# A change to a kernel

A Trainium2 kernel in Tile. Each change is traced through the code before it is run; then its result is given, and at the end why.

## The inputs

From the reference program:

~~~python
D_MODEL = 1024
BATCH = 1
SEQ = 1024
DEPTH = 2
DEC_BATCH = 8
DEC_SEQ = 1
PAST_LEN = 8192
PAGE_SIZE = 128
N_MIXERS = 2
N_RET_LAYERS = (DEPTH + 1) // 2
N_MLP_LAYERS = DEPTH // 2
RET_HEADS = 4
RET_DK = D_MODEL // RET_HEADS
RET_DV = 2 * RET_DK
RET_QKW = RET_HEADS * RET_DK
RET_VW = RET_HEADS * RET_DV
RET_CHUNK = 128
ROPE_BASE = 10000.0
MLP_WIDTH = 2 * D_MODEL
MLP_GROUPS = 8
MLP_GW = MLP_WIDTH // MLP_GROUPS
MLP_CHUNK = 128
ALPHA = (2 * DEPTH) ** 0.25
BETA = (8 * DEPTH) ** -0.25
LN_EPS = 1e-5
kernel_name = 'retnet_gmlp_interleaved_step'
_first_inputs = setup_inputs
_narrow_inputs = setup_inputs
~~~

The reference program's inputs, by name, type and shape:

~~~text
x_prompt: float32 [1, 1024, 1024]
x_sample: float32 [8, 1, 1024]
state_ret: float32 [1, 8, 4, 256, 512]
ln_gain: float32 [2, 1024]
ln_bias: float32 [2, 1024]
w_in_ret: float32 [1, 1024, 6144]
gn_gain_ret: float32 [1, 2048]
w_out_ret: float32 [1, 2048, 1024]
w_in_mlp: float32 [1, 1024, 6144]
ln_gain_mlp: float32 [1, 2048]
ln_bias_mlp: float32 [1, 2048]
w_spatial: float32 [1, 8, 128, 128]
b_spatial: float32 [1, 8, 128]
w_out_mlp: float32 [1, 2048, 1024]
~~~

## The kernel

This version passes the check below. Parts that the changes do not touch are left out, as marked.

~~~python
import math
from contextlib import ExitStack
import numpy as np
import concourse.bass as bass
import concourse.tile as tile
from concourse import mybir
from concourse._compat import with_exitstack
from concourse.masks import make_identity
F32 = mybir.dt.float32
F32R = mybir.dt.float32r
AF = mybir.ActivationFunctionType
ALU = mybir.AluOpType
PSUM = bass.MemoryType.PSUM
DRAM = bass.MemoryType.DRAM
D = 1024
SEQ = 1024
NB = 8
T = SEQ + NB
H = 4
DV = 512
KT = 8
TB = SEQ // 128
CH = 256
NCH = SEQ // CH
GR = 8
MW = 2048
PAST = 8192
ALPHA = 4.0 ** 0.25
EPS = 1e-5
CW = 344
# ... lines 31 to 33 left out
def retnet_gmlp_step(ctx: ExitStack, tc: tile.TileContext, a, o):
    nc = tc.nc
    act, dve, pool, pe, sp = nc.scalar, nc.vector, nc.gpsimd, nc.tensor, nc.sync
    ctx.enter_context(tc.manual_schedule())
    const = ctx.enter_context(tc.tile_pool(name="const", bufs=1))
    xp = ctx.enter_context(tc.tile_pool(name="xp", bufs=2))
    big = ctx.enter_context(tc.tile_pool(name="big", bufs=NSLOT))
    small = ctx.enter_context(tc.tile_pool(name="small", bufs=2))
    psp = ctx.enter_context(tc.tile_pool(name="psp", bufs=8, space=PSUM))
    dram = ctx.enter_context(tc.tile_pool(name="dram", bufs=1, space=DRAM))
    def S(name, shape=(128, T), dt=F32):
        return big.tile(list(shape), dt, tag="s", name=name)
    def PS(name):
        return psp.tile([128, 512], F32, tag="ps", name=name)
    def f(ap):
        return ap.bitcast(F32)
    def mm(out, lhs, rhs, start, stop):
        pe.matmul(out, lhs, rhs, start=start, stop=stop)
# ... lines 52 to 55 left out
    ident = const.tile([128, 128], F32, name="ident")
# ... lines 57 to 65 left out
    xd = const.tile([128, KT, 16], F32R, name="xd")
    yd = const.tile([128, 16, 16], F32R, name="yd")
    gd = const.tile([128, 16, NB], F32, name="gd")
    kd_dec = const.tile([128, H, 2, NB], F32, name="kd_dec")
# ... lines 70 to 73 left out
    qk_s = [dram.tile([128, 4, SEQ], F32, name=f"qk_s{h}") for h in range(H)]
    v_s = [dram.tile([128, TB, DV], F32, name=f"v_s{h}") for h in range(H)]
    g_s = [dram.tile([128, 4, SEQ], F32, name=f"g_s{h}") for h in range(H)]
    vd_s = [dram.tile([NB, DV], F32, name=f"vd_s{h}") for h in range(H)]
    x1_s = dram.tile([TB, 128, D], F32, name="x1_s")
    x1d_s = dram.tile([NB, D], F32, name="x1d_s")
    gv_s = [dram.tile([128, TB, 256], F32, name=f"gv_s{g}") for g in range(GR)]
    y_s = [dram.tile([128, 4, SEQ], F32, name=f"y_s{q}") for q in range(4)]
    raw, W = {}, {}
    NP = a["w"].shape[0]
    def wload(p):
        if p >= NP or p in raw:
# ... lines 86 to 120 stand in the diff
        hh, ll = W[p][half]
        return hh[:, k * cols:(k + 1) * cols], ll[:, k * cols:(k + 1) * cols]
    def fm_piece(p, xh, xl, evac, kt_outer=False, per_group=None):
        def one(ps, kt, blk, c):
            wh, wl = wk(p, kt, 4, 256)
            wh, wl = wh[:, blk * 128:blk * 128 + 128], wl[:, blk * 128:blk * 128 + 128]
            sl = slice(c * CW, (c + 1) * CW)
            mm3(ps[:, :CW], wh, wl, xh[:, kt, sl], xl[:, kt, sl], kt == 0, kt == KT - 1)
        if kt_outer:
            pss = {(c, b): PS(f"fm{p}_{c}_{b}") for c in range(3) for b in range(2)}
# ... lines 131 to 149 left out
    def tm_piece(p, xh, xl, xdec, evac, evac_dec, order=None, hook=None):
# ... lines 151 to 160 left out
        ps = PS(f"tmd{p}")
        for kt in range(KT):
            wh, wl = wk(p, kt, 4, 256)
# ... lines 164 to 166 left out
    def dec_fold(ps, n, name):
        t16 = small.tile([16, 512], F32, tag="t16", bufs=1, name=f"t16{name}")
        t8 = small.tile([NB, 512], F32, tag="t8", bufs=1, name=f"t8{name}")
        r8 = small.tile([NB, 512], F32, tag="r8", bufs=1, name=f"r8{name}")
        act.copy(t16[:, :n], ps[:16, :n])
        sp.dma_start(t8[:, :n], t16[8:16, :n])
        dve.tensor_tensor(r8[:, :n], t16[:8, :n], t8[:, :n], ALU.add)
        return r8
    def rstd_of(var, eps, np_, n, name):
        t = small.tile([128, 8], F32, tag="rs_t", name=f"rst{name}")
        r = small.tile([128, 8], F32, tag="rs_r", name=f"rsr{name}")
        if isinstance(eps, float):
            dve.tensor_scalar(t[:np_, :n], var, eps, None, ALU.add)
        else:
            dve.tensor_tensor(t[:np_, :n], var, eps, ALU.add)
        pool.tensor_tensor(r[:np_, :n], t[:np_, :n], mhalf[:np_, :n], ALU.pow)
# ... lines 183 to 214 stand in the diff
    def rotary(p, h, is_k):
        st = {}
        def evac(c, p1, p2):
            if c == 0:
                st["o"] = (S(f"ro{p}_0"), S(f"ro{p}_1"))
            o1, o2 = st["o"]
            tmp = S(f"rt{p}_{c}", (128, 2, CW))
            sl = slice(c * CW, (c + 1) * CW)
            dve.tensor_tensor(o1[:, sl], p1[:, :CW], cos[:, sl], ALU.mult)
            dve.tensor_tensor(tmp[:, 1], p1[:, :CW], sin[:, sl], ALU.mult)
            dve.tensor_tensor(tmp[:, 0], p2[:, :CW], sin[:, sl], ALU.mult)
            dve.tensor_tensor(o2[:, sl], p2[:, :CW], cos[:, sl], ALU.mult)
            pool.tensor_tensor(o1[:, sl], o1[:, sl], tmp[:, 0], ALU.subtract)
# ... lines 228 to 242 stand in the diff
        def evac(i, ps):
            if i % 4 == 0:
                st["t"] = S(f"v{p}_{i}", (128, 4, 256))
            t = st["t"]
            act.activation(t[:, i % 4, :], ps[:, :256], AF.Copy, scale=gneg[:, 2 * h + i % 2:2 * h + i % 2 + 1])
            if i % 4 == 3:
                sp.dma_start(v_s[h][:, i - 3:i + 1, part * 256:(part + 1) * 256], t)
        def dec(ps):
            r = dec_fold(ps, 256, f"v{p}")
            sp.dma_start(vd_s[h][:, part * 256:(part + 1) * 256], r[:, :256])
        return evac, dec
    def g_evac(p, h, part):
        st = {}
        def evac(c, p1, p2):
            if c == 0:
                st["t"] = (S(f"g{p}_0"), S(f"g{p}_1"))
            sl = slice(c * CW, (c + 1) * CW)
            for b, ps in enumerate((p1, p2)):
                t = st["t"][b]
                act.activation(t[:, sl], ps[:, :CW], AF.Silu)
                if c == 2:
# ... lines 264 to 303 stand in the diff
        y = small.tile([128, 4, NB], F32, tag="ydf", name=f"ydf{h}")
        for e in range(4):
            eb = 4 * h + e
# ... lines 307 to 354 stand in the diff
        if n >= NS:
            return
        h, c = divmod(n, NCH)
        r = R[n]
        r["qk"] = S(f"qk{n}", (128, 4, CH))
        r["v"] = S(f"vv{n}", (128, 2, DV))
        r["g"] = S(f"gg{n}", (128, 4, CH))
        sp.dma_start(r["qk"], qk_s[h][:, :, c * CH:(c + 1) * CH])
        sp.dma_start(r["v"], v_s[h][:, 2 * c:2 * c + 2, :])
        sp.dma_start(r["g"], g_s[h][:, :, c * CH:(c + 1) * CH])
    def r_split(n):
        if n >= NS:
            return
        r = R[n]
        for k in ("qk", "v"):
            hh = S(f"{k}h{n}", (128, 1024), F32R)
            ll = S(f"{k}l{n}", (128, 1024), F32R)
            src = r[k].rearrange("p a b -> p (a b)")
            act.copy(hh, src)
            pool.tensor_tensor(ll, src, f(hh), ALU.subtract)
            r[k + "h"], r[k + "l"] = hh, ll
    def r_pre(n):
# ... lines 377 to 379 left out
        ps = PS(f"kt{n}")
        for jb in range(2):
            for d in range(2):
                pe.transpose(ps[:, jb * 256 + d * 128:jb * 256 + (d + 1) * 128],
                             r["qk"][:, 2 + d, jb * 128:(jb + 1) * 128], ident)
        kd = S(f"kd{n}", (128, 2, 512), F32R)
        act.copy(kd[:, 0, :], ps)
        dve.tensor_tensor(kd[:, 1, :], ps, f(kd[:, 0, :]), ALU.subtract)
        r["kd"] = kd
        sc = PS(f"sc{n}")
        hh, ll = r["qkh"], r["qkl"]
        for jb in range(2):
            for d in range(2):
                ks = slice((2 + d) * CH + jb * 128, (2 + d) * CH + (jb + 1) * 128)
# ... lines 394 to 400 stand in the diff
        r["p"] = phl
    Tst = {}
    def r_state(n):
        h, c = divmod(n, NCH)
        r = R[n]
        kd, vh, vl = r["kd"], r["vh"], r["vl"]
        g256 = GAMMA[h] ** CH
        pss = []
        for d in range(2):
            ps = PS(f"st{n}_{d}")
# ... lines 411 to 422 left out
        if c < NCH - 1:
            sh = S(f"sh{n}", (128, 2, DV), F32R)
            sl = S(f"sl{n}", (128, 2, DV), F32R)
# ... lines 426 to 432 left out
    def r_inner(n):
        r = R[n]
        c = n % NCH
        r["o"] = [PS(f"o{n}_{ib}") for ib in range(2)]
        phl, vh, vl = r["p"], r["vh"], r["vl"]
        for ib in range(2):
            for jb in range(ib + 1):
                cs = slice(jb * CH + ib * 128, jb * CH + (ib + 1) * 128)
                vs = slice(jb * DV, (jb + 1) * DV)
                mm3(r["o"][ib], phl[:, 0, cs], phl[:, 1, cs], vh[:, vs], vl[:, vs], jb == 0, c == 0 and jb == ib)
    def r_cross(n):
        r = R[n]
        if n % NCH == 0:
            return
        sh, sl = r["s"]
        for ib in range(2):
            for d in range(2):
                qs = slice(d * CH + ib * 128, d * CH + (ib + 1) * 128)
                mm3(r["o"][ib], r["qkh"][:, qs], r["qkl"][:, qs], sh[:, d, :], sl[:, d, :], False, d == 1)
    def r_norm(n):
        h, c = divmod(n, NCH)
        r = R[n]
        st = small.tile([128, 2, 6], F32, tag="st", name=f"st{n}")
        mv = small.tile([128, 2, 2], F32, tag="mv", name=f"mv{n}")
        for ib in range(2):
            dve.bn_stats(st[:, ib, :], r["o"][ib])
            dve.bn_aggr(mv[:, ib, :], st[:, ib, :])
        rs = rstd_of(mv[:, :, 1], epsg[:, 2 * h:2 * h + 2], 128, 2, f"n{n}")
        nb = small.tile([128, 2], F32, tag="nb", name=f"nb{n}")
        dve.scalar_tensor_tensor(nb, mv[:, :, 0], -1.0, rs[:, 0:2], ALU.mult, ALU.mult)
        on = S(f"on{n}", (128, 2, DV))
        for ib in range(2):
            act.activation(on[:, ib, :], r["o"][ib], AF.Identity, bias=nb[:, ib:ib + 1], scale=rs[:, ib:ib + 1])
        r["on"] = on
    def r_y(n):
# ... lines 468 to 470 left out
        r = R[n]
        on = r["on"]
        for ep in range(2):
            ps = PS(f"y{n}_{ep}")
            for e in range(2):
                for ib in range(2):
                    pe.transpose(ps[:, e * CH + ib * 128:e * CH + (ib + 1) * 128],
                                 on[:, ib, (2 * ep + e) * 128:(2 * ep + e + 1) * 128], ident)
            for e in range(2):
                eb = 4 * h + 2 * ep + e
# ... lines 481 to 592 stand in the diff
                pe.transpose(ps[:, k * 128:(k + 1) * 128], t[:, (half * 4 + k) * 128:(half * 4 + k + 1) * 128], ident)
            sl = slice(tb * 128, (tb + 1) * 128)
            k4 = slice(half * 4, half * 4 + 4)
# ... lines 596 to 615 stand in the diff
        if tb == 4:
            wload(33)
        if tb >= 4:
# ... lines 619 to 625 stand in the diff
        def evac(i, ps):
            if i % 4 == 0:
                st["t"] = S(f"gv{g}_{i}", (128, 4, 256))
            t = st["t"]
            act.activation(t[:, i % 4, :], ps[:, :256], AF.Gelu)
            dve.bn_stats(vst[:, i, g, :], t[:, i % 4, :])
            if i % 4 == 3:
                sp.dma_start(gv_s[g][:, i - 3:i + 1, :], t)
        def dec(ps):
            r = dec_fold(ps, 256, f"gv{g}")
            act.activation(vd[g // 4][:, (g % 4) * 256:(g % 4 + 1) * 256], r[:, :256], AF.Gelu)
        return evac, dec
    p = 32
    for g in range(GR):
        ev, dec = gv_evac(g)
# ... lines 641 to 647 stand in the diff
    for tb in range(TB):
# ... lines 649 to 675 stand in the diff
        act.copy(mdT[:, 8 * i:8 * i + 8, :], ps[:, :8 * NB].rearrange("p (k t) -> p k t", k=8))
    y1d = const.tile([128, 16, 16], F32R, name="y1d")
    G = [dict() for _ in range(GR + 2)]
    def s_load(g):
        if g >= GR:
            return
        G[g]["v"] = []
        for half in range(2):
            t = S(f"lv{g}_{half}", (128, 4, 256))
            sp.dma_start(t, gv_s[g][:, half * 4:half * 4 + 4, :])
            G[g]["v"].append(t)
        gbw = S(f"gbw{g}", (128, 640))
        gt, bt, wr = gbw[:, 0:256], gbw[:, 256:512], gbw[:, 512:640]
# ... lines 689 to 691 left out
        G[g].update(gt=gt, bt=bt, wr=wr)
    def s_prep(g, part):
# ... lines 694 to 696 left out
        if part == 0:
            wr = q["wr"]
# ... lines 699 to 706 left out
        half, sub = divmod(part, 2)
# ... lines 708 to 712 left out
        if sub == 1:
            hh = S(f"vh{g}_{half}", (128, 4, 256), F32R)
            ll = S(f"vl{g}_{half}", (128, 4, 256), F32R)
# ... lines 716 to 718 left out
    def s_mix(g):
        q = G[g]
        wh, wl = q["w"]
        q["m"] = []
        for half in range(2):
            hh, ll = q["vhl"][half]
            t = S(f"mx{g}_{half}", (128, 4, 256))
            for c in range(2):
                ps = PS(f"mx{g}_{half}_{c}")
                mm3(ps, wh, wl, hh[:, 2 * c:2 * c + 2, :], ll[:, 2 * c:2 * c + 2, :], True, True)
                act.activation(t[:, 2 * c:2 * c + 2, :], ps.rearrange("p (a b) -> p a b", a=2), AF.Identity,
                               bias=bsp[:, g:g + 1])
            q["m"].append(t)
    def s_y(g, blk):
        q = G[g]
        fb = 2 * g + blk
        ug = q["u"][blk]
        for half in range(2):
# ... lines 737 to 746 stand in the diff
        dve.tensor_tensor(t, mdT[:, fb, :], ug[:, SEQ:T], ALU.mult)
        dve.tensor_copy(y1d[:, fb, 0:8], t)
        dve.tensor_tensor(y1d[:, fb, 8:16], t, f(y1d[:, fb, 0:8]), ALU.subtract)
    def ug_evac(g, func, key):
        def evac(c, p1, p2):
            if c == 0:
                G[g][key] = (S(f"{key}{g}_0"), S(f"{key}{g}_1"))
            sl = slice(c * CW, (c + 1) * CW)
# ... lines 755 to 766 stand in the diff
                    s_load(1)
            else:
                if i == 0:
                    s_load(g + 1)
                if i == 3:
                    s_y(g - 1, 0)
                if i == 5:
                    s_y(g - 1, 1)
                    G[g - 1].clear()
# ... lines 776 to 800 stand in the diff
    xs = np.asarray(inp["x_sample"]).reshape(NB, D)
    xt = np.concatenate([x, xs], axis=0).T.reshape(KT, 128, T)
    def w_in(w):
        n = w.shape[1] // 256
        return w.reshape(2, 4, 128, n, 256).transpose(3, 0, 2, 1, 4).reshape(n, 2, 128, 1024)
    def w_out(w):
        return w.reshape(4, 2, 2, 128, 2, 512).transpose(0, 4, 1, 3, 2, 5).reshape(8, 2, 128, 1024)
    a0 = w_in(np.asarray(inp["w_in_ret"])[0])
    q, k, v, g = a0[0:4], a0[4:8], a0[8:16], a0[16:24]
    order = []
# ... lines 811 to 821 left out
    half = 128
# ... lines 823 to 857 left out
~~~

## The check

Each version is built for the chip and then run in the instruction-level simulator with its race detector on. The run must end, and the outputs must be finite and agree with the reference within bounds. A version can fail by a data race, a semaphore race, a deadlock, NaN or inf, wrong values, a read of memory that it has not written, or a refusal by the build. The simulator fills memory that was never written with NaN and refuses most reads of bytes that still belong to an earlier tile. Tile gives a tile its slot at its first write; tiles of one tag take their slots in the order in which the code first writes them, while other ready work may be reordered; a deadlock over slots is found when the kernel is built.

## Change 1, to the kernel above

~~~diff
--- before.py
+++ after.py
@@ -86,35 +86,44 @@
             return
         raw[p] = []
         for half in range(2):
-            t = S(f"wr{p}_{half}", (128, 1024))
-            sp.dma_start(t, a["w"][p, half])
-            raw[p].append(t)
-    def wsplit(p, part):
+            wload_half(p, half)
+    def wload_half(p, half, cuts=1):
+        t = S(f"wr{p}_{half}", (128, 1024))
+        n = 1024 // cuts
+        for i in range(cuts):
+            sp.dma_start(t[:, i * n:(i + 1) * n], a["w"][p, half][:, i * n:(i + 1) * n])
+        raw.setdefault(p, []).append(t)
+    def wsplit(p, part, cuts=1):
         if p >= NP:
             return
         half, lo = divmod(part, 2)
         if part == 0:
             W[p] = []
         src = raw[p][half]
+        n = 1024 // cuts
         if lo == 0:
             t = S(f"wh{p}_{half}", (128, 1024), F32R)
-            act.copy(t, src)
             W[p].append([t])
         else:
             t = S(f"wl{p}_{half}", (128, 1024), F32R)
-            dve.tensor_tensor(t, src, f(W[p][half][0]), ALU.subtract)
             W[p][half].append(t)
-    bg = []
-    def drain(n=1):
-        for _ in range(n):
-            if bg:
-                bg.pop(0)()
-    def stream_step(p, g, nxt=True):
-        if not nxt:
-            return
-        if g == 0:
+        for i in range(cuts):
+            cs = slice(i * n, (i + 1) * n)
+            if lo == 0:
+                act.copy(t[:, cs], src[:, cs])
+            else:
+                dve.tensor_tensor(t[:, cs], src[:, cs], f(W[p][half][0][:, cs]), ALU.subtract)
+    HOLD_LOAD, HOLD_SPLIT = (24, 25, 31, 32, 33, 63), (24, 31, 32, 63)
+    later = []
+    def run_later():
+        todo, later[:] = later[:], []
+        for fn in todo:
+            fn()
+    def stream_step(p, g):
+        run_later()
+        if g == 0 and p + 2 not in HOLD_LOAD:
             wload(p + 2)
-        if 1 <= g <= 4:
+        if 1 <= g <= 4 and p + 1 not in HOLD_SPLIT:
             wsplit(p + 1, g - 1)
     def wk(p, kt, n_kt_half, cols):
         half, k = divmod(kt, n_kt_half)
@@ -183,32 +192,47 @@
         return r
     xh = xp.tile([128, KT, T], F32R, tag="x", name="xh")
     xl = xp.tile([128, KT, T], F32R, tag="x", name="xl")
-    wload(0)
     xr = {}
     def xload(kt):
         xr[kt] = S(f"xr{kt}")
         sp.dma_start(xr[kt], a["xT"][kt])
-    for kt in range(3):
-        xload(kt)
+    wload_half(0, 0, 4)
+    xload(0)
+    xload(1)
+    wload_half(0, 1)
+    for part in range(2):
+        wsplit(0, part, 4)
     cos, sin = S("cos"), S("sin")
-    for part in range(4):
-        wsplit(0, part)
     def xsplit(kt):
-        if kt + 3 < KT:
-            xload(kt + 3)
-        act.copy(xh[:, kt, :], xr[kt])
-        (dve if kt % 2 == 0 else pool).tensor_tensor(xl[:, kt, :], xr[kt], f(xh[:, kt, :]), ALU.subtract)
+        if kt == 0:
+            xload(2)
+            xload(3)
+        if kt + 4 < KT:
+            xload(kt + 4)
+        cuts = 3 if kt == 0 else 1
+        n = T // cuts
+        eng = dve if kt % 2 == 0 or kt == 1 else pool
+        for i in range(cuts):
+            cs = slice(i * n, (i + 1) * n)
+            act.copy(xh[:, kt, cs], xr[kt][:, cs])
+            eng.tensor_tensor(xl[:, kt, cs], xr[kt][:, cs], f(xh[:, kt, cs]), ALU.subtract)
+        if kt == 1:
+            wsplit(0, 2)
+            wsplit(0, 3)
         if kt == 3:
+            wload(1)
             sp.dma_start(cos, a["cos"])
             sp.dma_start(sin, a["sin"])
-        if kt == 5:
-            wload(1)
             sp.dma_start(gneg, a["gneg"])
             sp.dma_start(epsg, a["epsg"])
             sp.dma_start(gng, a["gng"])
             sp.dma_start(bsp, a["bsp"])
             sp.dma_start(w00, a["ws"][:, 0, 0].partition_broadcast(NB))
             sp.dma_start(b00, a["bsr"][:, 0].partition_broadcast(NB))
+            wload(2)
+        if kt == 7:
+            for part in range(4):
+                wsplit(1, part)
     qza = S("qza", (128, H, 2, 128), F32R)
     pool.memset(f(qza), 0.0)
     qz = {h: qza[:, h] for h in range(H)}
@@ -228,15 +252,17 @@
             pool.tensor_tensor(o2[:, sl], o2[:, sl], tmp[:, 1], ALU.add)
             if c < 2:
                 return
-            for b, t in enumerate((o1, o2)):
-                sp.dma_start(qk_s[h][:, 2 * is_k + b, :], t[:, :SEQ])
-                td = t[:, SEQ:T]
-                if is_k:
-                    act.mul(kd_dec[:, h, b, :], td, 1.0 / 16.0)
-                else:
-                    z = qz[h]
-                    act.copy(z[:, b, 0:120:17], td)
-                    dve.tensor_tensor(z[:, b, 8:128:17], td, f(z[:, b, 0:120:17]), ALU.subtract)
+            def dec():
+                for b, t in enumerate((o1, o2)):
+                    sp.dma_start(qk_s[h][:, 2 * is_k + b, :], t[:, :SEQ])
+                    td = t[:, SEQ:T]
+                    if is_k:
+                        pool.tensor_scalar(kd_dec[:, h, b, :], td, 1.0 / 16.0, None, ALU.mult)
+                    else:
+                        z = qz[h]
+                        dve.tensor_copy(z[:, b, 0:120:17], td)
+                        dve.tensor_tensor(z[:, b, 8:128:17], td, f(z[:, b, 0:120:17]), ALU.subtract)
+            later.append(lambda: later.append(dec))
         return evac
     def v_evac(p, h, part):
         st = {}
@@ -264,40 +290,68 @@
                     sp.dma_start(g_s[h][:, 2 * part + b, :], t[:, :SEQ])
                     act.copy(gd[:, 4 * h + 2 * part + b, :], t[:, SEQ:T])
         return evac
-    dec_ps, vbc = {}, {}
-    s0t = {}
-    def dec_load(h, b):
+    dec_ps, vbc, U = {}, {}, {}
+    NU = H * NB
+    def dec_load(n):
+        if n >= NU:
+            return
+        h, b = divmod(n, NB)
         if b % 2 == 0:
-            vbc[h, b // 2] = S(f"vbc{h}_{b}", (128, 2, DV))
-            sp.dma_start(vbc[h, b // 2], vd_s[h][b:b + 2, :].partition_broadcast(128))
-        s0t[h, b] = S(f"s0_{h}_{b}", (128, 2, DV))
-        sp.dma_start(s0t[h, b], a["state"][b, h].rearrange("(d p) e -> p d e", p=128))
-    def dec_unit(h, b):
-        s = s0t.pop((h, b))
-        t = S(f"dt{h}_{b}", (128, 2, DV))
-        vb = vbc[h, b // 2][:, b % 2, :]
+            vbc[n // 2] = S(f"vbc{n}", (128, 2, DV))
+            sp.dma_start(vbc[n // 2], vd_s[h][b:b + 2, :].partition_broadcast(128))
+        U[n] = {"s": S(f"s0_{n}", (128, 2, DV))}
+        sp.dma_start(U[n]["s"], a["state"][b, h].rearrange("(d p) e -> p d e", p=128))
+    def dec_update(n):
+        if n >= NU:
+            return
+        h, b = divmod(n, NB)
+        s = U[n]["s"]
+        t = S(f"dt{n}", (128, 2, DV))
+        vb = vbc[n // 2][:, b % 2, :]
         for d in range(2):
             act.activation(t[:, d, :], vb, AF.Copy, scale=kd_dec[:, h, d, b:b + 1])
         dve.scalar_tensor_tensor(s, s, GAMMA[h], t, ALU.mult, ALU.add)
         sp.dma_start(o["rs"][b, h].rearrange("(d p) e -> p d e", p=128), s)
-        sh = S(f"dh{h}_{b}", (128, 2, DV), F32R)
-        sl = S(f"dl{h}_{b}", (128, 2, DV), F32R)
+    def dec_split(n):
+        if not 0 <= n < NU:
+            return
+        s = U[n]["s"]
+        sh = S(f"dh{n}", (128, 2, DV), F32R)
+        sl = S(f"dl{n}", (128, 2, DV), F32R)
         act.copy(sh, s)
         pool.tensor_tensor(sl, s, f(sh), ALU.subtract)
+        U[n]["hl"] = (sh, sl)
+    def dec_mm(n):
+        if not 0 <= n < NU:
+            return
+        h, b = divmod(n, NB)
+        sh, sl = U.pop(n)["hl"]
         if b == 0:
             dec_ps[h] = PS(f"dps{h}")
         for d in range(2):
             z = qz[h][:, d, b * 16:(b + 1) * 16]
             mm(dec_ps[h][:16, :], z, sh[:, d, :], b == 0 and d == 0, False)
             mm(dec_ps[h][:16, :], z, sl[:, d, :], False, b == NB - 1 and d == 1)
-    def dec_finish(h):
+        if b == NB - 1:
+            dec_norm(h)
+    def dec_step(n):
+        dec_load(n + 3)
+        dec_split(n - 1)
+        dec_update(n)
+        dec_mm(n - 2)
+    dec_r = {}
+    def dec_norm(h):
         r = dec_fold(dec_ps[h], DV, f"o{h}")
         st = small.tile([128, 2, 6], F32, tag="st", name=f"dst{h}")
         mv = small.tile([128, 2, 2], F32, tag="mv", name=f"dmv{h}")
-        dve.bn_stats(st[:NB, 0, :], r)
-        dve.bn_aggr(mv[:NB, 0, :], st[:NB, 0, :])
-        rs = rstd_of(mv[:NB, 0, 1:2], EPS, NB, 1, f"d{h}")
-        dve.tensor_scalar(r, r, mv[:NB, 0, 0:1], rs[:NB, 0:1], ALU.subtract, ALU.mult)
+        def norm():
+            dve.bn_stats(st[:NB, 0, :], r)
+            dve.bn_aggr(mv[:NB, 0, :], st[:NB, 0, :])
+            rs = rstd_of(mv[:NB, 0, 1:2], EPS, NB, 1, f"d{h}")
+            dve.tensor_scalar(r, r, mv[:NB, 0, 0:1], rs[:NB, 0:1], ALU.subtract, ALU.mult)
+        later.append(norm)
+        later.append(lambda: later.append(lambda: dec_y(h, r)))
+    def dec_y(h, r):
         ps = PS(f"dyt{h}")
         for e in range(4):
             pe.transpose(ps[:, e * NB:(e + 1) * NB], r[:, e * 128:(e + 1) * 128], ident[:NB, :NB])
@@ -307,48 +361,9 @@
             dve.scalar_tensor_tensor(y[:, e, :], ps[:, e * NB:(e + 1) * NB], gng[:, eb:eb + 1], gd[:, eb, :],
                                      ALU.mult, ALU.mult)
         e4 = slice(4 * h, 4 * h + 4)
-        act.copy(yd[:, e4, 0:8], y)
+        dve.tensor_copy(yd[:, e4, 0:8], y)
         dve.tensor_tensor(yd[:, e4, 8:16], y, f(yd[:, e4, 0:8]), ALU.subtract)
-    p = 0
-    for h in range(H):
-        for which in range(2):
-            if p == 0:
-                fm_piece(p, xh, xl, rotary(p, h, which), kt_outer=True, per_group=xsplit)
-                dve.tensor_copy(xd[:, :, 0:8], f(xh[:, :, SEQ:T]))
-                dve.tensor_copy(xd[:, :, 8:16], f(xl[:, :, SEQ:T]))
-                wload(2)
-                for part in range(4):
-                    wsplit(1, part)
-            else:
-                fm_piece(p, xh, xl, rotary(p, h, which))
-            p += 1
-        for part in range(2):
-            ev, dec = v_evac(p, h, part)
-            tm_piece(p, xh, xl, xd, ev, dec)
-            p += 1
-    for h in range(H):
-        units = list(range(NB))
-        for part in range(2):
-            def hook(g, h=h, part=part):
-                if part == 0 and g == 0:
-                    dec_load(h, 0)
-                    if h:
-                        dec_finish(h - 1)
-                if g in (1, 2, 3, 5):
-                    b = part * 4 + (1, 2, 3, 5).index(g)
-                    if b + 1 < NB:
-                        dec_load(h, b + 1)
-                    dec_unit(h, b)
-            if p == 23:
-                break_stream = True
-            fm_piece(p, xh, xl, g_evac(p, h, part), per_group=hook)
-            p += 1
-    dec_finish(H - 1)
-    mask = S("mask", (128, 2, CH))
-    pool.memset(mask, 1.0)
-    pool.affine_select(out=mask, in_=mask, pattern=[[-128, 2], [1, CH]], compare_op=ALU.is_ge,
-                       fill=0.0, base=0, channel_multiplier=-1)
-    yT = [xp.tile([128, KT, T], F32, tag="x", name=f"yT{i}") for i in range(2)]
+    yT, RC = [], {}
     NS = H * NCH
     R = [dict() for _ in range(NS + 3)]
     def r_load(n):
@@ -394,7 +409,7 @@
                 qs = slice(d * CH, (d + 1) * CH)
                 mm3(sc[:, jb * CH:(jb + 1) * CH], hh[:, ks], ll[:, ks], hh[:, qs], ll[:, qs], d == 0, d == 1)
         pt = S(f"p{n}", (128, 512))
-        dve.tensor_tensor(pt, sc, mask.rearrange("p a b -> p (a b)"), ALU.mult)
+        dve.tensor_tensor(pt, sc, RC["mask"].rearrange("p a b -> p (a b)"), ALU.mult)
         phl = S(f"phl{n}", (128, 2, 512), F32R)
         act.copy(phl[:, 0, :], pt)
         pool.tensor_tensor(phl[:, 1, :], pt, f(phl[:, 0, :]), ALU.subtract)
@@ -481,112 +496,162 @@
                 dve.scalar_tensor_tensor(yT[eb // 8][:, eb % 8, c * CH:(c + 1) * CH], ps[:, e * CH:(e + 1) * CH],
                                          gng[:, eb:eb + 1], r["g"][:, 2 * ep + e, :], ALU.mult, ALU.mult)
         r.clear()
-    r_load(0)
-    r_split(0)
-    r_load(1)
-    r_split(1)
-    r_pre(0)
-    r_load(2)
-    for n in range(NS):
-        r_pre(n + 1)
-        r_state(n)
-        r_inner(n)
-        r_y(n - 1)
-        r_cross(n)
-        r_norm(n)
-        r_split(n + 2)
-        r_load(n + 3)
-    r_y(NS - 1)
-    def out_proj(p0, ysrc, ydec, xres, xdres, layer, fin, fin_dec, tail, split_done=False):
-        pre = []
-        gain = bias = None
-        yhl = {}
-        def ysplit(q, t2):
+    class OutProj:
+        def __init__(self, p0, ysrc, yload, ydec, xres, xdres, layer):
+            self.p0, self.ysrc, self.yload, self.ydec = p0, ysrc, yload, ydec
+            self.xres, self.xdres, self.layer = xres, xdres, layer
+            self.pre, self.yhl, self.dps, self.L = {}, {}, [], {}
+        def ysplit(self, q, t2):
             if q > 3:
                 return
-            src = ysrc(q, t2)
-            hh = S(f"yh{p0}_{q}_{t2}", (128, 4, 256), F32R)
-            ll = S(f"yl{p0}_{q}_{t2}", (128, 4, 256), F32R)
+            src = self.ysrc(q, t2)
+            hh = S(f"yh{self.p0}_{q}_{t2}", (128, 4, 256), F32R)
+            ll = S(f"yl{self.p0}_{q}_{t2}", (128, 4, 256), F32R)
             act.copy(hh, src)
             (pool if t2 % 2 else dve).tensor_tensor(ll, src, f(hh), ALU.subtract)
-            yhl[q, t2] = (hh, ll)
-        for t2 in range(4):
-            ysplit(0, t2)
-        for tb in range(TB):
-            t = S(f"pre{p0}_{tb}", (128, D))
-            sp.dma_start(t, xres[tb * 128:(tb + 1) * 128, :])
-            pre.append(t)
-        pred = S(f"pred{p0}", (NB, D))
-        sp.dma_start(pred, xdres)
-        dps = [PS(f"pd{p0}_{n}") for n in range(2)]
-        def group(q, n, tb):
-            pp = p0 + 2 * q + n
+            self.yhl[q, t2] = (hh, ll)
+        def pre_load(self, tb):
+            if tb < TB:
+                t = self.pre[tb] = S(f"pre{self.p0}_{tb}", (128, D))
+                sp.dma_start(t, self.xres[tb * 128:(tb + 1) * 128, :])
+            elif tb == TB:
+                t = self.pre[tb] = S(f"pred{self.p0}", (NB, D))
+                sp.dma_start(t, self.xdres)
+        def group(self, q, n, tb):
+            pp = self.p0 + 2 * q + n
             ps = PS(f"op{pp}_{tb}")
-            hh, ll = yhl[q, tb // 2]
+            hh, ll = self.yhl[q, tb // 2]
             sl = slice((tb % 2) * 128, (tb % 2) * 128 + 128)
             for k in range(4):
                 wh, wl = wk(pp, k, 2, 512)
                 mm3(ps, hh[:, k, sl], ll[:, k, sl], wh, wl, k == 0, k == 3)
-            dst = pre[tb][:, n * 512:(n + 1) * 512]
+            dst = self.pre[tb][:, n * 512:(n + 1) * 512]
             if q == 0:
                 dve.scalar_tensor_tensor(dst, dst, ALPHA, ps, ALU.mult, ALU.add)
             else:
                 dve.tensor_tensor(dst, dst, ps, ALU.add)
-        def dec_group(q, n):
-            pp = p0 + 2 * q + n
+        def dec_group(self, q, n):
+            pp = self.p0 + 2 * q + n
             for k in range(4):
                 wh, wl = wk(pp, k, 2, 512)
-                lhs = ydec[:, 4 * q + k, :]
-                mm(dps[n][:16, :], lhs, wh, q == 0 and k == 0, False)
-                mm(dps[n][:16, :], lhs, wl, False, q == 3 and k == 3)
-        for q in range(3):
-            for n in range(2):
-                for tb in range(TB):
-                    stream_step(p0 + 2 * q + n, tb)
-                    group(q, n, tb)
-                    if n == 1 and tb % 2 == 1:
-                        ysplit(q + 1, tb // 2)
-                dec_group(q, n)
-        pl = p0 + 6
-        for part in range(4):
-            wsplit(pl + 1, part)
-        gain, bias = S(f"lng{p0}", (128, D)), S(f"lnb{p0}", (128, D))
-        sp.dma_start(gain, a["lng"][layer].partition_broadcast(128))
-        sp.dma_start(bias, a["lnb"][layer].partition_broadcast(128))
-        for n in range(2):
-            dec_group(3, n)
-        for n in range(2):
-            r = dec_fold(dps[n], 512, f"pd{p0}_{n}")
-            dve.scalar_tensor_tensor(pred[:, n * 512:(n + 1) * 512], pred[:, n * 512:(n + 1) * 512], ALPHA, r,
-                                     ALU.mult, ALU.add)
-        def ln(t, np_, name, deferred):
-            st = small.tile([128, 2, 6], F32, tag="st", name=f"lst{name}")
-            mv = small.tile([128, 2, 2], F32, tag="mv", name=f"lmv{name}")
+                lhs = self.ydec[:, 4 * q + k, :]
+                mm(self.dps[n][:16, :], lhs, wh, q == 0 and k == 0, False)
+                mm(self.dps[n][:16, :], lhs, wl, False, q == 3 and k == 3)
+        def dec_pre(self, n):
+            r = dec_fold(self.dps[n], 512, f"pd{self.p0}_{n}")
+            dst = self.pre[TB][:, n * 512:(n + 1) * 512]
+            dve.scalar_tensor_tensor(dst, dst, ALPHA, r, ALU.mult, ALU.add)
+        def stats(self, tb):
+            np_ = NB if tb == TB else 128
+            t = self.pre[tb]
+            st = small.tile([128, 2, 6], F32, tag="st", name=f"lst{self.p0}_{tb}")
+            mv = small.tile([128, 2, 2], F32, tag="mv", name=f"lmv{self.p0}_{tb}")
             for i in range(2):
                 dve.bn_stats(st[:np_, i, :], t[:, i * 512:(i + 1) * 512])
             dve.bn_aggr(mv[:np_, 0, :], st[:np_, :, :])
-            rs = rstd_of(mv[:np_, 0, 1:2], EPS, np_, 1, f"l{name}")
-            nb = small.tile([128, 2], F32, tag="nb", name=f"lnb{name}")
+            self.L[tb] = (mv, rstd_of(mv[:np_, 0, 1:2], EPS, np_, 1, f"l{self.p0}_{tb}"), np_)
+        def norm(self, tb, cuts=1):
+            mv, rs, np_ = self.L[tb]
+            t = self.pre[tb]
+            nb = small.tile([128, 2], F32, tag="nb", name=f"lnb{self.p0}_{tb}")
             dve.scalar_tensor_tensor(nb[:np_, 0:1], mv[:np_, 0, 0:1], -1.0, rs[:np_, 0:1], ALU.mult, ALU.mult)
-            act.activation(t, t, AF.Identity, bias=nb[:np_, 0:1], scale=rs[:np_, 0:1])
-            dve.tensor_tensor(t, t, gain[:np_, :], ALU.mult)
-            pool.tensor_tensor(t, t, bias[:np_, :], ALU.add)
-        for tb in range(TB):
-            for n in range(2):
-                group(3, n, tb)
-            if tb == 0:
-                ln(pred, NB, f"{p0}d", False)
-                fin_dec(pred)
-            ln(pre[tb], 128, f"{p0}_{tb}", False)
-            tail(tb)
-            fin(tb, pre[tb])
-    x1 = {}
+            n = D // cuts
+            for i in range(cuts):
+                cs = slice(i * n, (i + 1) * n)
+                act.activation(t[:, cs], t[:, cs], AF.Identity, bias=nb[:np_, 0:1], scale=rs[:np_, 0:1])
+        def affine(self, tb):
+            np_ = self.L[tb][2]
+            t, gain, bias = self.pre[tb], self.gain[:np_], self.bias[:np_]
+            a_, b_ = slice(0, 512), slice(512, 1024)
+            pool.tensor_tensor(t[:, a_], t[:, a_], gain[:, a_], ALU.mult)
+            dve.tensor_tensor(t[:, b_], t[:, b_], gain[:, b_], ALU.mult)
+            pool.tensor_tensor(t, t, bias, ALU.add)
+        def affine_last(self, tb, store):
+            t, gain, bias = self.pre[tb], self.gain, self.bias
+            for i in range(2):
+                cs = slice(i * 512, (i + 1) * 512)
+                dve.tensor_tensor(t[:, cs], t[:, cs], gain[:, cs], ALU.mult)
+                dve.tensor_tensor(t[:, cs], t[:, cs], bias[:, cs], ALU.add)
+                store(cs)
+        def run(self, fin, extra, last, early=None):
+            p0 = self.p0
+            self.dps = [PS(f"pd{p0}_{n}") for n in range(2)]
+            for q in range(3):
+                for n in range(2):
+                    for tb in range(TB):
+                        stream_step(p0 + 2 * q + n, tb)
+                        if q == 0 and n == 0:
+                            self.pre_load(tb + 2)
+                        if n == 1 and q < 3:
+                            if tb == 0:
+                                self.yload(q + 1, 0)
+                            if tb % 2 == 0 and tb < 6:
+                                self.yload(q + 1, tb // 2 + 1)
+                        if early:
+                            early(q, n, tb)
+                        self.group(q, n, tb)
+                        if n == 1 and tb % 2 == 1:
+                            self.ysplit(q + 1, tb // 2)
+                    self.dec_group(q, n)
+                    if q == 2 and n == 0:
+                        wload(p0 + 7)
+            self.gain, self.bias = S(f"lng{p0}", (128, D)), S(f"lnb{p0}", (128, D))
+            sp.dma_start(self.gain, a["lng"][self.layer].partition_broadcast(128))
+            sp.dma_start(self.bias, a["lnb"][self.layer].partition_broadcast(128))
+            self.group(3, 0, 0)
+            wsplit(p0 + 7, 0)
+            wsplit(p0 + 7, 1)
+            self.group(3, 0, 1)
+            wsplit(p0 + 7, 2)
+            wsplit(p0 + 7, 3)
+            for tb in range(TB):
+                run_later()
+                if tb + 2 < TB:
+                    self.group(3, 0, tb + 2)
+                extra(tb)
+                self.group(3, 1, tb)
+                self.stats(tb)
+                if tb:
+                    self.affine(tb - 1)
+                    fin(tb - 1, self.pre[tb - 1])
+                self.norm(tb, 2 if last and tb == TB - 1 else 1)
+                if tb == 1:
+                    for n in range(2):
+                        self.dec_group(3, n)
+                    self.dec_pre(0)
+                if tb == 2:
+                    self.dec_pre(1)
+                if tb == 3:
+                    self.stats(TB)
+                    self.norm(TB)
+                if tb == 4:
+                    self.affine(TB)
+                    fin(TB, self.pre[TB])
+            if last:
+                self.affine_last(TB - 1, lambda cs: fin(TB - 1, self.pre[TB - 1], cs))
+            else:
+                self.affine(TB - 1)
+                fin(TB - 1, self.pre[TB - 1])
+    x1 = {"pend": []}
     x1d = const.tile([128, KT, 16], F32R, name="x1d")
     def fin_b(tb, t):
-        sp.dma_start(x1_s[tb], t)
-        x1["pend"] = x1.get("pend", []) + [(tb, t)]
+        sp.dma_start(x1_s[tb] if tb < TB else x1d_s, t)
+        x1["pend"].append((tb, t))
     def x1_transpose():
         tb, t = x1["pend"].pop(0)
+        if "h" not in x1:
+            x1["h"] = xp.tile([128, KT, T], F32R, tag="x", name="x1h")
+            x1["l"] = xp.tile([128, KT, T], F32R, tag="x", name="x1l")
+        if tb == TB:
+            ps = PS("xtd")
+            for k in range(KT):
+                pe.transpose(ps[:, k * NB:(k + 1) * NB], t[:, k * 128:(k + 1) * 128], ident[:NB, :NB])
+            pk = ps[:, :KT * NB].rearrange("p (k t) -> p k t", k=KT)
+            act.copy(x1["h"][:, :, SEQ:T], pk)
+            dve.tensor_tensor(x1["l"][:, :, SEQ:T], pk, f(x1["h"][:, :, SEQ:T]), ALU.subtract)
+            dve.tensor_copy(x1d[:, :, 0:8], f(x1["h"][:, :, SEQ:T]))
+            dve.tensor_copy(x1d[:, :, 8:16], f(x1["l"][:, :, SEQ:T]))
+            return
         for half in range(2):
             ps = PS(f"xt{tb}_{half}")
             for k in range(4):
@@ -596,20 +661,10 @@
             p4 = ps.rearrange("p (k t) -> p k t", k=4)
             act.copy(x1["h"][:, k4, sl], p4)
             dve.tensor_tensor(x1["l"][:, k4, sl], p4, f(x1["h"][:, k4, sl]), ALU.subtract)
-    def fin_dec_b(t):
-        sp.dma_start(x1d_s, t)
-        x1["h"] = xp.tile([128, KT, T], F32R, tag="x", name="x1h")
-        x1["l"] = xp.tile([128, KT, T], F32R, tag="x", name="x1l")
-        ps = PS("xtd")
-        for k in range(KT):
-            pe.transpose(ps[:, k * NB:(k + 1) * NB], t[:, k * 128:(k + 1) * 128], ident[:NB, :NB])
-        pk = ps[:, :KT * NB].rearrange("p (k t) -> p k t", k=KT)
-        act.copy(x1["h"][:, :, SEQ:T], pk)
-        dve.tensor_tensor(x1["l"][:, :, SEQ:T], pk, f(x1["h"][:, :, SEQ:T]), ALU.subtract)
-        dve.tensor_copy(x1d[:, :, 0:8], f(x1["h"][:, :, SEQ:T]))
-        dve.tensor_copy(x1d[:, :, 8:16], f(x1["l"][:, :, SEQ:T]))
-    def tail_b(tb):
-        if tb >= 2:
+    def extra_b(tb):
+        if tb >= 3:
+            x1_transpose()
+        if tb == 7:
             x1_transpose()
         if tb == 3:
             wload(32)
@@ -619,7 +674,72 @@
             wsplit(32, tb - 4)
     def ysrc_b(q, t2):
         return yT[q // 2][:, (q % 2) * 4:(q % 2) * 4 + 4, t2 * 256:(t2 + 1) * 256]
-    out_proj(24, ysrc_b, yd, a["x"], a["xs"], 0, fin_b, fin_dec_b, tail_b)
+    outb = OutProj(24, ysrc_b, lambda q, t2: None, yd, a["x"], a["xs"], 0)
+    p = 0
+    for h in range(H):
+        for which in range(2):
+            if p == 0:
+                fm_piece(p, xh, xl, rotary(p, h, which), kt_outer=True, per_group=xsplit)
+                dve.tensor_copy(xd[:, :, 0:8], f(xh[:, :, SEQ:T]))
+                dve.tensor_copy(xd[:, :, 8:16], f(xl[:, :, SEQ:T]))
+            else:
+                fm_piece(p, xh, xl, rotary(p, h, which))
+            p += 1
+        for part in range(2):
+            ev, dec = v_evac(p, h, part)
+            tm_piece(p, xh, xl, xd, ev, dec)
+            p += 1
+    for n in range(3):
+        dec_load(n)
+    for h in range(H):
+        for part in range(2):
+            def hook(g, h=h, part=part):
+                if g in (1, 2, 4, 5):
+                    dec_step((2 * h + part) * 4 + (1, 2, 4, 5).index(g))
+                if h == H - 1 and part == 1:
+                    if g == 3:
+                        r_load(0)
+                    if g == 4:
+                        r_load(1)
+                    if g == 5:
+                        r_split(0)
+            fm_piece(p, xh, xl, g_evac(p, h, part), per_group=hook)
+            p += 1
+    yT.extend(xp.tile([128, KT, T], F32, tag="x", name=f"yT{i}") for i in range(2))
+    mask = RC["mask"] = S("mask", (128, 2, CH))
+    pool.memset(mask, 1.0)
+    pool.affine_select(out=mask, in_=mask, pattern=[[-128, 2], [1, CH]], compare_op=ALU.is_ge,
+                       fill=0.0, base=0, channel_multiplier=-1)
+    r_split(1)
+    dec_step(NU)
+    r_pre(0)
+    r_load(2)
+    for n in range(NS):
+        if n == 1:
+            dec_step(NU + 1)
+        if n >= 2:
+            run_later()
+        r_pre(n + 1)
+        r_split(n + 2)
+        r_state(n)
+        r_inner(n)
+        r_y(n - 1)
+        r_cross(n)
+        r_norm(n)
+        r_load(n + 3)
+        if n == NS - 5:
+            wload(24)
+        if n == NS - 4:
+            wload(25)
+        if n >= NS - 4:
+            wsplit(24, n - NS + 4)
+        if n == NS - 1:
+            for t2 in range(4):
+                outb.ysplit(0, t2)
+            outb.pre_load(0)
+            outb.pre_load(1)
+    r_y(NS - 1)
+    outb.run(fin_b, extra_b, False)
     vd = [S(f"vd{i}", (NB, 1024)) for i in range(2)]
     def gv_evac(g):
         st = {}
@@ -641,7 +761,7 @@
         hook = None
         if g == 0:
             def hook(i):
-                if x1["pend"] and i in (2, 4):
+                if x1["pend"] and i in (1, 3):
                     x1_transpose()
         tm_piece(p, x1["h"], x1["l"], x1d, ev, dec, hook=hook)
         p += 1
@@ -649,27 +769,38 @@
         dve.bn_aggr(vmv[:, tb, :], vst[:, tb, :, :])
     rs = rstd_of(vmv[:, :, 1], EPS, 128, 8, "v")
     dve.tensor_copy(vrs, rs)
-    dst = small.tile([128, 4, 6], F32, tag="dst4", name="vdst")
-    dmv = small.tile([128, 2, 2], F32, tag="mv", name="vdmv")
-    for i in range(4):
-        dve.bn_stats(dst[:NB, i, :], vd[i // 2][:, (i % 2) * 512:(i % 2 + 1) * 512])
-    dve.bn_aggr(dmv[:NB, 0, :], dst[:NB, :, :])
-    drs = rstd_of(dmv[:NB, 0, 1:2], EPS, NB, 1, "vd")
-    def vdec(i):
+    VD = {}
+    def vd_stats():
+        dst = small.tile([128, 4, 6], F32, tag="dst4", bufs=1, name="vdst")
+        dmv = small.tile([128, 2, 2], F32, tag="dmv4", bufs=1, name="vdmv")
+        for i in range(4):
+            dve.bn_stats(dst[:NB, i, :], vd[i // 2][:, (i % 2) * 512:(i % 2 + 1) * 512])
+        dve.bn_aggr(dmv[:NB, 0, :], dst[:NB, :, :])
+        VD["m"] = dmv
+        drs = rstd_of(dmv[:NB, 0, 1:2], EPS, NB, 1, "vd")
+        VD["r"] = small.tile([128, 8], F32, tag="drs4", bufs=1, name="vdrs")
+        dve.tensor_copy(VD["r"][:NB, 0:1], drs[:NB, 0:1])
+    def vd_load(i):
         gb = S(f"vdg{i}", (NB, 1024))
         bb = S(f"vdb{i}", (NB, 1024))
         sl = slice(i * 1024, (i + 1) * 1024)
         sp.dma_start(gb, a["mlng"][0, sl].partition_broadcast(NB))
         sp.dma_start(bb, a["mlnb"][0, sl].partition_broadcast(NB))
+        VD[i] = (gb, bb)
+    def vd_norm(i):
+        gb, bb = VD[i]
+        sl = slice(i * 1024, (i + 1) * 1024)
         t = vd[i]
-        dve.scalar_tensor_tensor(t, t, dmv[:NB, 0, 0:1], gb, ALU.subtract, ALU.mult)
-        dve.scalar_tensor_tensor(t, t, drs[:NB, 0:1], bb, ALU.mult, ALU.add)
+        dve.scalar_tensor_tensor(t, t, VD["m"][:NB, 0, 0:1], gb, ALU.subtract, ALU.mult)
+        dve.scalar_tensor_tensor(t, t, VD["r"][:NB, 0:1], bb, ALU.mult, ALU.add)
         sp.dma_start(o["mv"][:, sl], t)
-        m = S(f"md{i}", (NB, 1024))
+        m = VD["d", i] = S(f"md{i}", (NB, 1024))
         for g in range(4):
             cs = slice(g * 256, (g + 1) * 256)
             gg = 4 * i + g
             dve.tensor_scalar(m[:, cs], t[:, cs], w00[:, gg:gg + 1], b00[:, gg:gg + 1], ALU.mult, ALU.add)
+    def vd_tr(i):
+        m = VD["d", i]
         ps = PS(f"md{i}")
         for k in range(8):
             pe.transpose(ps[:, k * NB:(k + 1) * NB], m[:, k * 128:(k + 1) * 128], ident[:NB, :NB])
@@ -737,10 +868,9 @@
             ps = PS(f"yt{g}_{blk}_{half}")
             for k in range(4):
                 pe.transpose(ps[:, k * 128:(k + 1) * 128], q["m"][half][:, k, blk * 128:(blk + 1) * 128], ident)
-            y = S(f"y{g}_{blk}_{half}", (128, 512)) if half == 0 else q["yt"]
-            q["yt"] = y
             if half == 0:
-                y = q["yt"] = S(f"yy{g}_{blk}", (128, 1024))
+                q["yt"] = S(f"yy{g}_{blk}", (128, 1024))
+            y = q["yt"]
             dve.tensor_tensor(y[:, half * 512:(half + 1) * 512], ps, ug[:, half * 512:(half + 1) * 512], ALU.mult)
         sp.dma_start(y_s[fb // 4][:, fb % 4, :], q["yt"])
         t = small.tile([128, NB], F32, tag="ydt", name=f"ydt{fb}")
@@ -755,12 +885,17 @@
             for b, ps in enumerate((p1, p2)):
                 act.activation(G[g][key][b][:, sl], ps[:, :CW], func)
         return evac
+    YC = {}
+    def yload_c(q, t2):
+        if q > 3:
+            return
+        t = YC[q, t2] = S(f"ly{q}_{t2}", (128, 4, 256))
+        sp.dma_start(t, y_s[q][:, :, t2 * 256:(t2 + 1) * 256])
+    outc = OutProj(56, lambda q, t2: YC.pop((q, t2)), yload_c, y1d, x1_s.rearrange("t p d -> (t p) d"), x1d_s, 1)
     s_load(0)
     for g in range(GR):
         def hook_u(i, g=g):
             if g == 0:
-                if i in (1, 2):
-                    vdec(i - 1)
                 if 2 <= i <= 5:
                     s_prep(0, i - 2)
                 if i == 5:
@@ -776,25 +911,41 @@
         def hook_g(i, g=g):
             if i == 0:
                 s_mix(g)
-            if i >= 2:
-                s_prep(g + 1, i - 2)
+            if g == 0:
+                if i == 0:
+                    vd_load(0)
+                    vd_load(1)
+                if i == 1:
+                    vd_stats()
+                if i in (3, 4):
+                    vd_norm(i - 3)
+            if g < GR - 1:
+                if i >= 2:
+                    s_prep(g + 1, i - 2)
+            else:
+                if i in (0, 2):
+                    yload_c(0, i)
+                    yload_c(0, i + 1)
+                if i in (1, 3):
+                    outc.ysplit(0, i - 1)
+                    outc.ysplit(0, i)
+                if i == 4:
+                    outc.pre_load(0)
+                    outc.pre_load(1)
+            if g == 0 and i == 5:
+                vd_tr(0)
+                vd_tr(1)
         fm_piece(40 + 2 * g, x1["h"], x1["l"], ug_evac(g, AF.Gelu, "u"), per_group=hook_u)
         fm_piece(41 + 2 * g, x1["h"], x1["l"], ug_evac(g, AF.Silu, "s"), per_group=hook_g)
         for b in range(2):
             u, s_ = G[g]["u"][b], G[g]["s"][b]
             pool.tensor_tensor(u, u, s_, ALU.mult)
-    s_y(GR - 1, 0)
-    s_y(GR - 1, 1)
-    G[GR - 1].clear()
-    def ysrc_c(q, t2):
-        t = S(f"ly{q}_{t2}", (128, 4, 256))
-        sp.dma_start(t, y_s[q][:, :, t2 * 256:(t2 + 1) * 256])
-        return t
-    def fin_c(tb, t):
-        sp.dma_start(o["yp"][tb * 128:(tb + 1) * 128, :], t)
-    def fin_dec_c(t):
-        sp.dma_start(o["ys"], t)
-    out_proj(56, ysrc_c, y1d, x1_s.rearrange("t p d -> (t p) d"), x1d_s, 1, fin_c, fin_dec_c, lambda tb: None)
+    def last_y(q, n, tb):
+        if q == 0 and n == 0 and tb in (2, 4):
+            s_y(GR - 1, tb // 2 - 1)
+    def fin_c(tb, t, cs=slice(0, D)):
+        sp.dma_start(o["ys"] if tb == TB else o["yp"][tb * 128:(tb + 1) * 128, cs], t[:, cs] if tb < TB else t)
+    outc.run(fin_c, lambda tb: None, True, last_y)
 def _arrays(inp):
     c = np.ascontiguousarray
     x = np.asarray(inp["x_prompt"]).reshape(SEQ, D)
~~~

### Trace

1. Hunks in order.
- Weights: `wload_half`, cuts in `wsplit`, HOLD lists, `later`/`run_later` replace `bg`/`drain`; tag "s".
- Start: `xload`/`xsplit` reordered, kt 0 in three cuts.
- Rotary: the decode part is deferred through `later`, on pool and dve.
- Decode state: units 0 to 31 in a pipeline (`dec_step`); one PSUM tile per head; `dec_norm` and `dec_y` deferred.
- Retention: mask through `RC`, `r_split(n + 2)` earlier, weights 24 and 25 loaded inside.
- `OutProj` replaces `out_proj`: `pre`, `yhl`, `dps`, `stats`, `norm`, `affine`, `run`.
- `x1["pend"]`: the decode row joins the list; `extra_b` replaces `tail_b`; the hook moves to `i in (1, 3)`.
- gMLP: `vdec` becomes `vd_stats`, `vd_load`, `vd_norm`, `vd_tr`; `yload_c` moves forward; the last `s_y` runs inside the output projection.

2. Are all weight pieces loaded and split before use? Piece 0 comes from `wload_half(0, 0, 4)` and `wload_half(0, 1)`, with `raw.setdefault` making the list. Cuts of 4 give 256 columns. `wsplit(0, 2)` and `(0, 3)` run at kt 1, before kt 4 needs half 1. Pieces 1 and 2 load at kt 3; 1 is split at kt 7. `stream_step(21, 0)` loads 23, and 24 and 25 are held. They load at n = 11 and 12, and 24 splits at n = 12 to 15. Piece 24 as a step splits 25 and loads 26; step 28 loads 30; 31 is loaded by `wload(p0 + 7)` and split before `group(3, 1, 0)`. Pieces 32 and 33 come from `extra_b`. At the end, 63 follows the route of 31. None is missing.

3. Do the three cuts of x cover T? T // 3 = 344 and 3 × 344 = 1032, so every column is written. `xload(2)` and `xload(3)` at kt 0 and `kt + 4` afterwards cover 4 to 7 once each.

4. Does the deferred rotary part arrive in time? `later.append(lambda: later.append(dec))` takes two `run_later` calls. The last rotary piece is 13, so `dec` runs in the first groups of piece 14. `kd_dec` and `qz` are first used in piece 16. The pool operation reads SBUF and writes SBUF, so GpSimd's lack of PSUM access, which the Trainium skill states, is not hit.

5. Decode pipeline. Units 0, 1, 2 load first; `dec_step(n)` loads n + 3, splits n − 1, updates n and multiplies n − 2. At n = 0 the guards skip negative numbers. `dec_split(n)` reads `s` one step after its update. Hooks run n = 0 to 31 over eight pieces of four. Then `dec_step(32)` splits 31 and multiplies 30; `dec_step(33)` at n = 1 multiplies 31. `dec_norm(3)` leaves `norm` and a lambda; n = 2 runs `norm`, n = 3 runs `dec_y`. All of `yd` is written before `outb.run`. No other `dec_fold` takes the single r8 buffer in between, which closes that question.

6. Slots of "s". In the retention loop `r_split(n + 2)` now precedes `r_state(n)`. A count at n = 13: mask 1; g and on of 12, 2; sh and sl, 2; chunks 13 and 14, about 7 each; chunk 15, 7; raw 24, raw 25 and one split, 5; about 31. `NSLOT` stands in a left-out line, so a build deadlock can be neither shown nor excluded here.

7. Is `x1` complete when the gMLP reads it? `run` does, per tb, `extra(tb)`, then `if tb:` `fin(tb - 1, ...)`, and `if tb == 4:` `fin(TB, self.pre[TB])`. After the loop comes `fin(TB - 1, ...)`. `fin_b` does `x1["pend"].append((tb, t))` for each, the decode row included: nine pushes in the order 0, 1, 2, 3, 8, 4, 5, 6, 7.

8. Pops. `extra_b` calls `x1_transpose()` for `tb >= 3` and once more at `tb == 7`.
- tb 3: list [0, 1], pops 0; then 2 is pushed.
- tb 4: pops 1; pushes 3 and 8.
- tb 5: pops 2; pushes 4.
- tb 6: pops 3; pushes 5.
- tb 7: pops 8 and 4; pushes 6, and after the loop 7.
Six pops leave [5, 6, 7].

9. Who pops the rest? Only `if x1["pend"] and i in (1, 3): x1_transpose()`, and the hook is defined only when `g == 0`; other calls pass `hook=None`. With one hook call per block index, two pops take 5 and 6. Block 7 stays in the list for ever. The version before had eight list entries with the decode row handled separately, six pops in `tail_b` and two in the hook at 2 and 4: eight against eight. Now it is nine against eight.

10. Consequence. Columns 896 to 1023 of `x1["h"]` and `x1["l"]` have no writer: the only writes are `[:, k4, sl]` with sl from tb, and `[:, :, SEQ:T]`. The tm_piece of p = 32 reads block 7, and `fm_piece` of 40 onward reads columns to 1031. The two xp slots held `yT` before, so those bytes still belong to an earlier tile, and the simulator refuses that read. The body of `tm_piece` is left out; only a hook called more than once at i = 1 or 3 would save it, and the guard on `x1["pend"]` would allow that.

11. Remaining places. `vd_tr` at g 0, i 5 writes `mdT` before `s_y(0, 0)` reads it at g = 1. `vd_stats` copies the rstd into its own buffer. `yload_c(0, ...)` reads `y_s[0]`, whose fb 0 to 3 come from g = 0 and 1. `s_y(7, ...)` stores at tb 2 and 4 of the first part, and `yload_c(3, ...)` reads `y_s[3]` from q = 2 onward. `dps` is opened with `start` at q = 0, k = 0 and closed at q = 3, k = 3, before `dec_pre` reads it; each n has its own bank.

12. Weighing. The slot count of step 6 is only possible trouble, and would show at build. The missing ninth transpose follows from the printed lines on every schedule, and it is met at block 7 of piece 32. The forecast is a refused read of bytes that the new `x1` tiles never wrote.

Verdict before the run: it reads memory that it has not written, or goes out of bounds (chance of passing: 8 in 100).

### Result

The version read memory that it had not written, or went out of bounds.

~~~text
RuntimeError: Attempt to read data for sbuf tensor x1h_8572 (id: 867) accessed memory that's potentially conflicting with
  - yT0_5688 (line 708, id: 452)
~~~

## Trying a fix

Steps 9 and 10 found this fault. The message's x1h_8572 (id 867) is the new `x1["h"]`, still unwritten where block 7 belongs; yT0_5688 (line 708, id 452) is the earlier tile of that xp slot. A repair must supply the ninth pop; `extra_b` has finished rows ready at tb 6.

~~~diff
--- before.py
+++ after.py
@@ -665,5 +665,5 @@
         if tb >= 3:
             x1_transpose()
-        if tb == 7:
+        if tb >= 6:
             x1_transpose()
         if tb == 3:
~~~

At tb 6 the list is [3, 8, 4] and loses 3 and 8; at tb 7 it is [4, 5] and loses both. Blocks 6 and 7 remain for the hook's two pops, likely before their blocks are read. No pop meets an empty list, and no extra "s" tile is held longer. The added PSUM use is two short-lived tiles. The chief risk is a second fault in the gMLP or output part that this read hid. Chance of passing: 85 in 100.

The patched version passed the check.

The run confirms that a ninth pop in `extra_b` completes `x1`; the patched version was not run on a chip. That the hook's two pops come before the reads of blocks 6 and 7 rests on the left-out body of `tm_piece`, and only the pass bears it out. It cures the fault and keeps the whole change, but puts two transposes between the groups of tb 6 as well as tb 7. The forecast's "no extra "s" tile is held longer" is false: row 7's tile, free after its store in the failing version, now waits for the hook's pop at 3. No other printed place needs mending.

## Why change 1 failed

The deciding rule is the code's own count: each `x1_transpose` pops one entry and fills one part of `x1["h"]` and `x1["l"]`, so the pops must equal the pushes. The kernel before balanced: eight pushes, six pops in `tail_b`, two in the hook, with the decode row apart in `fin_dec_b`. A chip would be harmed: it would use stale `yT` numbers as activations (not run).

The trace in hindsight. Steps 7 to 10 decided it, and they hold. The body of `tm_piece` and the value of `NSLOT` are left out: step 10's escape, a hook called more than once at an index, is refuted by the failure. Step 6's doubt over slots is settled too, since the failing version built and ran, and the patched version keeps the same retention loop. The places closed in steps 2 to 5 and 11 stand unchanged in the patched version.

To carry over. When an entry that was handled separately joins a shared list that scheduled hooks drain, count pushes against every pop site; a guard such as `if x1["pend"]` hides an excess of pops but does nothing for a shortage.
